# A change to a kernel

A Trainium2 kernel in Tile. Each change is traced through the code before it is run; then its result is given, and at the end why.

## The inputs

From the reference program:

~~~python
D_MODEL = 1024
BATCH = 1
SEQ = 512
DEPTH = 2
HEAD_DIM = 64
PLE_DIM = 256
D_FF = 4 * D_MODEL
EPS = 1e-6
GDN_WIDTH = D_MODEL // 4
GDN_HEADS = GDN_WIDTH // HEAD_DIM
CONV_WIDTH = 4
GDN_CHUNK = 64
MLSTM_WIDTH = D_MODEL // 4
MLSTM_HEADS = MLSTM_WIDTH // HEAD_DIM
MLSTM_CHUNK = 64
GATE_SOFTCAP = 15.0
SWA_WIDTH = D_MODEL - GDN_WIDTH - MLSTM_WIDTH
SWA_Q_HEADS = SWA_WIDTH // HEAD_DIM
SWA_KV_HEADS = SWA_Q_HEADS // 4
SWA_GROUP = SWA_Q_HEADS // SWA_KV_HEADS
SWA_WINDOW = 128
SWA_BLOCK = 128
ROPE_THETA = 500000.0
ROPE_DIM = HEAD_DIM // 4
MIX_WIDTH = GDN_WIDTH + MLSTM_WIDTH + SWA_WIDTH
IN_SPLITS = (
    GDN_WIDTH, GDN_WIDTH, GDN_WIDTH, GDN_WIDTH, GDN_HEADS, GDN_HEADS,
    MLSTM_WIDTH, MLSTM_WIDTH, MLSTM_WIDTH, MLSTM_WIDTH, MLSTM_HEADS, MLSTM_HEADS,
    SWA_WIDTH, SWA_KV_HEADS * HEAD_DIM, SWA_KV_HEADS * HEAD_DIM,
)
IN_COLS = sum(IN_SPLITS)
kernel_name = 'hybrid_gdn_mlstm_swa_trunk'
~~~

The reference program's inputs, by name, type and shape:

~~~text
x: float32 [1, 512, 1024]
p: float32 [2, 1, 512, 256]
positions: int32 [1, 512]
w_in: float32 [2, 1024, 2832]
conv_w: float32 [2, 4, 768]
gdn_a_log: float32 [2, 4]
gdn_dt_bias: float32 [2, 4]
gdn_norm: float32 [2, 64]
mlstm_i_bias: float32 [2, 4]
mlstm_f_bias: float32 [2, 4]
mlstm_norm: float32 [2, 256]
attn_sinks: float32 [2, 8]
w_out: float32 [2, 1024, 1024]
norm_mix: float32 [2, 1024]
norm_mlp: float32 [2, 1024]
w_up: float32 [2, 1024, 4096]
w_down: float32 [2, 4096, 1024]
norm_ple: float32 [2, 1024]
w_ple_gate: float32 [2, 1024, 1024]
w_ple_proj: float32 [2, 256, 1024]
norm_final: float32 [1024]
~~~

## The kernel

This version passes the check below. Parts that the changes do not touch are left out, as marked.

~~~python
from contextlib import ExitStack
import numpy as np
import concourse.bass as bass
import concourse.tile as tile
from concourse import mybir
from concourse._compat import with_exitstack
F32 = mybir.dt.float32
F32R = mybir.dt.float32r
I32 = mybir.dt.int32
U8 = mybir.dt.uint8
ACTF = mybir.ActivationFunctionType
ALU = mybir.AluOpType
AX = mybir.AxisListType
PSUM = bass.MemoryType.PSUM
DRAM = bass.MemoryType.DRAM
T = 512
D = 1024
L = 2
NB = 4
EPS = 1e-6
BIG = 1e30
NU = 22
MAGIC = float(0x5F3759DF)
ROUND = 12582912.0
C_ID = 0
C_ZM = 128
C_PM = 256
C_PD = 384
C_ML = 512
C_MG = 640
C_ONE = 768
C_IND = 896
C_SC = 898
C_N = 912
S_CONV = 0
S_GMIX = 24
S_GMLP = 32
S_GPLE = 40
S_GDN = 48
S_MLN = 49
S_SINK = 51
S_BIAS = 59
S_ALOG = 75
S_N = 79
@with_exitstack
def trunk(ctx, tc, xT, pT, pos, wfm, wtm, consts, negi, smalls, gfin, out, dbg=None, depth=L):
    nc = tc.nc
    V, A, G, PE = nc.vector, nc.scalar, nc.gpsimd, nc.tensor
    cp = ctx.enter_context(tc.tile_pool(name="cp", bufs=1))
    wp = ctx.enter_context(tc.tile_pool(name="wp", bufs=1))
    xs = ctx.enter_context(tc.tile_pool(name="xs", bufs=1))
    tp = ctx.enter_context(tc.tile_pool(name="tp", bufs=1))
    dp = ctx.enter_context(tc.tile_pool(name="dp", bufs=2, space=DRAM))
    pp = ctx.enter_context(tc.tile_pool(name="pp", bufs=1, space=PSUM))
    def mm_tile(name="mm"):
        return pp.tile([128, 512], F32, tag="mm", name=name, bufs=2)
    def ps_tile(shape, name):
        return pp.tile(shape, F32, tag="pg", name=name, bufs=3)
    def pa_tile(shape, name):
        return pp.tile(shape, F32, tag="pa", name=name, bufs=3)
    def f(ap):
        return ap.bitcast(F32)
    def dump(name, ap):
        if dbg is not None and name in dbg:
            nc.sync.dma_start(out=dbg[name], in_=ap)
    cst = cp.tile([128, C_N], F32, name="cst")
    nc.sync.dma_start(out=cst, in_=consts)
    ident = cst[:, C_ID:C_ID + 128]
    zm = cst[:, C_ZM:C_ZM + 128]
    pm = cst[:, C_PM:C_PM + 128]
    pd = cst[:, C_PD:C_PD + 128]
    ml = cst[:, C_ML:C_ML + 128]
    mg = cst[:, C_MG:C_MG + 128]
    ones = cst[:, C_ONE:C_ONE + 128]
    ind = cst[:, C_IND:C_IND + 2]
    sc = cst[:, C_SC:C_SC + 14]
    X = []
    for m in range(8):
        x_t = cp.tile([128, T], F32, tag="X", name="X", bufs=8)
        nc.sync.dma_start(out=x_t, in_=xT[m])
        X.append(x_t)
    sm = []
    for l in range(depth):
        s_t = cp.tile([128, S_N], F32, name=f"sm{l}")
        nc.sync.dma_start(out=s_t, in_=smalls[l])
        sm.append(s_t)
    gf = cp.tile([128, 8], F32, name="gf")
    nc.sync.dma_start(out=gf, in_=gfin)
    lem = cp.tile([128, 4, 128], U8, name="lem")
    for h in range(4):
        V.scalar_tensor_tensor(lem[:, h, :], ident, 1.0, ml, ALU.add, ALU.subtract)
    NCH = wfm.shape[1]
    state = {"next": 0, "q": [], "cur": None, "pos": 0}
    total = depth * NCH
    def hp_(n=1500):
        return tc.high_priority(offset=n)
    def w_load(i):
        with hp_():
            return w_load_(i)
    def w_load_(i):
        raw = wp.tile([128, 1024], F32, tag="raw", name="raw", bufs=2)
        nc.sync.dma_start(out=raw, in_=wfm[i // NCH, i % NCH])
        hi = wp.tile([128, 1024], F32R, tag="whi", name="whi", bufs=2)
        A.activation(out=hi, in_=raw, func=ACTF.Copy)
        lo = wp.tile([128, 1024], F32R, tag="wlo", name="wlo", bufs=2)
        (G if i % NCH < 27 else V).tensor_tensor(lo, raw, f(hi), ALU.subtract)
        return hi, lo
    def w_ahead(n):
        while len(state["q"]) < n and state["next"] < total:
            state["q"].append(w_load(state["next"]))
            state["next"] += 1
    def w_next():
        if state["cur"] is None or state["pos"] == 8:
            w_ahead(2)
            state["cur"] = state["q"].pop(0)
            state["pos"] = 0
        p = state["pos"]
        state["pos"] += 1
        hi, lo = state["cur"]
        return hi[:, p * 128:(p + 1) * 128], lo[:, p * 128:(p + 1) * 128]
    def mm3(ps, acts, start, stop):
        n = len(acts)
        for k, (ah, al) in enumerate(acts):
            wh, wl = w_next()
            PE.matmul(out=ps, lhsT=wh, rhs=ah, start=start and k == 0, stop=False)
            PE.matmul(out=ps, lhsT=wh, rhs=al, start=False, stop=False)
            PE.matmul(out=ps, lhsT=wl, rhs=ah, start=False, stop=stop and k == n - 1)
    def rsqrt(y, x, shape, pool, tag):
        t = pool.tile(shape, F32, tag=tag + "w", name=tag + "w", bufs=2)
        V.tensor_scalar(t.bitcast(I32), x.bitcast(I32), 1, None, ALU.logical_shift_right)
        V.tensor_scalar(y.bitcast(I32), t.bitcast(I32), -1.0, MAGIC, ALU.mult, ALU.add)
        for _ in range(3):
            V.tensor_tensor(t, y, y, ALU.mult)
            V.scalar_tensor_tensor(t, t, -0.5, x, ALU.mult, ALU.mult)
            V.scalar_tensor_tensor(y, t, 1.5, y, ALU.add, ALU.mult)
    def split(src, pool, tag, nbufs, gain=None):
        hi = pool.tile([128, T], F32R, tag=tag, name=tag + "h", bufs=nbufs)
        lo = pool.tile([128, T], F32R, tag=tag, name=tag + "l", bufs=nbufs)
        if gain is None:
            A.activation(out=hi, in_=src, func=ACTF.Copy)
            V.tensor_tensor(lo, src, f(hi), ALU.subtract)
        else:
            A.activation(out=hi, in_=src, func=ACTF.Copy, scale=gain)
            V.scalar_tensor_tensor(lo, src, gain, f(hi), ALU.mult, ALU.subtract)
        return hi, lo
    class Norm:
        def __init__(self):
            self.acc = tp.tile([128, T], F32, tag="acc", name="acc", bufs=1)
            self.n = 0
        def add(self, m):
            if self.n == 0:
                A.activation(out=self.acc, in_=X[m], func=ACTF.Square)
            else:
                q = tp.tile([128, T], F32, tag="sq", name="sq", bufs=2)
                A.activation(out=q, in_=X[m], func=ACTF.Square)
                (G if self.n < 6 else V).tensor_tensor(self.acc, self.acc, q, ALU.add)
            self.n += 1
        def finish(self):
# ... lines 159 to 162 left out
            ms = tp.tile([128, NB], F32, tag="ms", name="ms", bufs=2)
            V.tensor_scalar(ms, ps, 1.0 / D, EPS, ALU.mult, ALU.add)
            rT = tp.tile([128, NB], F32, tag="rT", name="rT", bufs=2)
            rsqrt(rT, ms, [128, NB], tp, "rn")
            pr = ps_tile([128, T], "rb")
            for b in range(NB):
                PE.matmul(out=pr[:, b * 128:(b + 1) * 128], lhsT=rT[:, b:b + 1].broadcast_to([128, 128]), rhs=ident,
                          start=True, stop=True)
            R = tp.tile([128, T], F32, tag="R", name="R", bufs=1)
            A.activation(out=R, in_=pr, func=ACTF.Copy)
            ri = tp.tile([128, NB], F32, tag="ri", name="ri", bufs=2)
            V.tensor_tensor(ri, ms, rT, ALU.mult)
            return rT, ri, R
    rope_d = dp.tile([2, 128, T], F32, name="rope_d", bufs=1)
    def rope_tables(us):
        pi = us([128, T], "pi").bitcast(I32)
        nc.sync.dma_start(out=pi, in_=pos.broadcast_to([128, T]))
        ang = us([128, T], "ang")
        V.tensor_copy(ang, pi)
        V.tensor_scalar(ang, ang, sc[:, 0:1], None, ALU.mult)
        for dst, off in ((1, 0.0), (0, 0.25)):
            k = us([128, T], "k")
            V.tensor_scalar(k, ang, float(np.float32(1.0 / (2 * np.pi))), off, ALU.mult, ALU.add)
            V.tensor_scalar(k, k, ROUND, ROUND, ALU.add, ALU.subtract)
            r = us([128, T], "r")
            V.scalar_tensor_tensor(r, k, -PI2[0], ang, ALU.mult, ALU.add)
            for c in PI2[1:]:
                V.scalar_tensor_tensor(r, k, -c, r, ALU.mult, ALU.add)
            if off:
                V.tensor_scalar(r, r, float(np.float32(np.pi / 2)), None, ALU.add)
            V.tensor_scalar(r, r, PI_LO, -PI_LO, ALU.min, ALU.max)
            A.activation(out=k, in_=r, func=ACTF.Sin)
            if dst:
                V.tensor_scalar(k, k, sc[:, 1:2], None, ALU.mult)
            nc.sync.dma_start(out=rope_d[dst], in_=k)
            dump(("rope_c", "rope_s")[dst], k)
    xd = dp.tile([8, 128, T], F32, tag="xd", name="xd", bufs=1)
    XS = [None] * 8
    nrm = Norm()
    for m in range(8):
        XS[m] = split(X[m], xs, "xs", 18, sm[0][:, S_GMIX + m:S_GMIX + m + 1])
        nrm.add(m)
    for l in range(depth):
        s_l = sm[l]
        mix = ExitStack()
        mp = mix.enter_context(tc.tile_pool(name=f"mp{l}", bufs=1))
        def tt(shape, name, bufs=1, tag=None, dt=F32):
            return mp.tile(shape, dt, tag=tag or name, name=name, bufs=bufs)
        def us(shape, name):
            return mp.tile(shape, F32, tag="s", name=name, bufs=7)
        def ms_(shape, name):
            return mp.tile(shape, F32, tag="m", name=name, bufs=7)
        def zs_(shape, name):
            return mp.tile(shape, F32, tag="z", name=name, bufs=2)
        def ws(shape, name):
            return mp.tile(shape, F32, tag="w4", name=name, bufs=2)
        def g2(shape, name):
            return mp.tile(shape, F32, tag="g2", name=name, bufs=3)
        def xt(shape, name):
            return cp.tile(shape, F32, tag="X", name=name, bufs=8)
        def q4(name):
            return mp.tile([128, T], F32, tag="q4", name=name, bufs=4)
        rT, rI, R = nrm.finish()
        dump(f"R{l}", R)
        V65m = tt([128, NB, 4, 65], "V65m")
        V65s = tt([128, NB, 2, 65], "V65s")
        r2T = tt([128, NB], "r2T")
        V.tensor_tensor(r2T, rT, rT, ALU.mult)
        V.tensor_copy(V65m[:, :, :, 64], rT.unsqueeze(2).broadcast_to([128, NB, 4]))
        G.memset(V65s[:, :, :, 64:65], 1.0)
        Gt = tt([128, NB, 16], "Gt")
        pst = [(ps_tile if b < 2 else pa_tile)([128, 400], "tok") for b in range(NB)]
        for c in range(4):
            raw = wp.tile([128, 1024], F32, tag="raw", name="raw", bufs=2)
            nc.sync.dma_start(out=raw[:, 0:800], in_=wtm[l, c])
            hi = wp.tile([128, 1024], F32R, tag="whi", name="whi", bufs=2)
            A.activation(out=hi[:, 0:800], in_=raw[:, 0:800], func=ACTF.Copy)
            lo = wp.tile([128, 1024], F32R, tag="wlo", name="wlo", bufs=2)
            V.tensor_tensor(lo[:, 0:800], raw[:, 0:800], f(hi[:, 0:800]), ALU.subtract)
            for kk in range(2):
                k = 2 * c + kk
                xh, xl = XS[k]
                wh, wl = hi[:, kk * 400:kk * 400 + 400], lo[:, kk * 400:kk * 400 + 400]
                for b in range(NB):
                    bs = slice(b * 128, (b + 1) * 128)
                    PE.matmul(out=pst[b], lhsT=xh[:, bs], rhs=wh, start=k == 0, stop=False)
                    PE.matmul(out=pst[b], lhsT=xh[:, bs], rhs=wl, start=False, stop=False)
                    PE.matmul(out=pst[b], lhsT=xl[:, bs], rhs=wh, start=False, stop=k == 7)
        for b in range(NB):
            r_b = rT[:, b:b + 1]
            V.tensor_scalar(Gt[:, b, :], pst[b][:, 384:400], r_b, None, ALU.mult)
            A.activation(out=V65m[:, b, :, 0:64], in_=pst[b][:, 0:256].rearrange("p (h d) -> p h d", h=4),
                         func=ACTF.Copy, scale=r2T[:, b:b + 1])
            A.activation(out=V65s[:, b, :, 0:64], in_=pst[b][:, 256:384].rearrange("p (h d) -> p h d", h=2),
                         func=ACTF.Copy, scale=r_b)
        V.tensor_tensor(Gt, Gt, s_l[:, S_BIAS:S_BIAS + 16].unsqueeze(1).broadcast_to([128, NB, 16]), ALU.add)
        beta = tt([128, NB, 4], "beta")
        A.activation(out=beta, in_=Gt[:, :, 0:4], func=ACTF.Tanh, scale=0.5)
        V.tensor_scalar(beta, beta, 0.5, 0.5, ALU.mult, ALU.add)
        cap = tt([128, NB, 8], "cap")
        A.activation(out=cap, in_=Gt[:, :, 8:16], func=ACTF.Tanh, scale=1.0 / 15.0)
# ... lines 264 to 271 left out
        A.activation(out=z8, in_=z8, func=ACTF.Exp, scale=-1.0)
# ... lines 273 to 285 left out
        A.activation(out=cvec[:, 0:4], in_=s_l[:, S_ALOG:S_ALOG + 4], func=ACTF.Exp)
# ... lines 287 to 300 left out
        A.activation(out=igr, in_=prB, func=ACTF.Copy)
# ... lines 302 to 311 left out
        scr = dp.tile([8, T], F32, tag="scr", name="scr")
# ... lines 313 to 327 left out
        def proj():
            ps = mm_tile("proj")
            mm3(ps, XS, True, True)
            return ps
        eg = tt([128, NB, 4], "eg")
        A.activation(out=eg, in_=gcc, func=ACTF.Exp)
        egl = tt([128, NB, 4], "egl")
        A.activation(out=egl, in_=col[:, 2, :, 0:4], func=ACTF.Exp)
        ekd = tt([128, NB, 4], "ekd")
        V.tensor_tensor(ekd, col[:, 2, :, 0:4], gcc, ALU.subtract)
        A.activation(out=ekd, in_=ekd, func=ACTF.Exp)
        qT, kT, vT = [], [], []
        pss = ps_tile([128, NB, 2, 4], "pss")
        for i in range(6):
            ps = proj()
            raw = us([128, 3 + T], "craw")
            G.memset(raw[:, 0:3], 0.0)
            V.tensor_tensor(raw[:, 3:3 + T], ps, R, ALU.mult)
            c_t = us([128, T], "cc")
            w0 = S_CONV + i * 4
            V.tensor_scalar(c_t, raw[:, 0:T], s_l[:, w0:w0 + 1], None, ALU.mult)
            for j in range(1, 4):
                V.scalar_tensor_tensor(c_t, raw[:, j:j + T], s_l[:, w0 + j:w0 + j + 1], c_t, ALU.mult, ALU.add)
            th = us([128, T], "th")
            A.activation(out=th, in_=c_t, func=ACTF.Tanh, scale=0.5)
            nm = ("qT", "kT", "vT")[i // 2]
            o_t = us([128, T], "vT") if i >= 4 else tt([128, T], f"{nm}{i % 2}")
            V.scalar_tensor_tensor(o_t, th, 1.0, c_t, ALU.add, ALU.mult)
            (qT, kT, vT)[i // 2].append(o_t)
            if i < 4:
                sq = us([128, T], "sqq")
                A.activation(out=sq, in_=o_t, func=ACTF.Square)
                t2 = i % 2
                for b in range(NB):
                    PE.matmul(out=pss[:, b, i // 2, 2 * t2:2 * t2 + 2], lhsT=sq[:, b * 128:(b + 1) * 128], rhs=ind,
                              start=True, stop=True)
        ssq = tt([128, NB, 2, 4], "ssq")
        V.tensor_scalar(ssq, pss, 4 * EPS, None, ALU.add)
        sk_ = ssq[:, :, 1, :]
        rk = tt([128, NB, 4], "rk")
        skc = tt([128, NB, 4], "skc")
        V.tensor_copy(skc, sk_)
        rsqrt(rk, skc, [128, NB, 4], mp, "rk")
        cv = tt([128, NB, 4], "cv")
        V.scalar_tensor_tensor(cv, rk, 0.5, beta, ALU.mult, ALU.mult)
        cA = tt([128, NB, 4], "cA")
        V.tensor_tensor(cA, rk, rk, ALU.mult)
        V.tensor_tensor(cA, cA, beta, ALU.mult)
        cS = tt([128, NB, 4], "cS")
        V.scalar_tensor_tensor(cS, cA, -1.0, eg, ALU.mult, ALU.mult)
        fq = tt([128, NB, 4], "fq")
        V.tensor_scalar(fq, ssq[:, :, 0, :], 64 * EPS, None, ALU.mult)
        kd = [tt([128, 4, 64], "kd", bufs=2) for _ in range(NB)]
        vb = [tt([128, 4, 64], f"vb{b}") for b in range(NB)]
        for src, dst, scl in ((kT, kd, ekd), (vT, vb, cv)):
            for b in range(NB):
                pt = ps_tile([128, 4, 64], "pt")
                for t2 in range(2):
                    PE.transpose(pt[:, 2 * t2:2 * t2 + 2, :].rearrange("p a d -> p (a d)"),
                                 src[t2][:, b * 128:(b + 1) * 128], ident)
                V.tensor_tensor(dst[b], pt, scl[:, b, :].unsqueeze(2).broadcast_to([128, 4, 64]), ALU.mult)
        At, PT = [], []
        Ab = ws([128, 32, 32], "Ab")
        scA = dp.tile([16, 4, 32, 32], F32, tag="scA", name="scA")
        scX = dp.tile([16, 4, 32, 32], F32, tag="scX", name="scX")
        for b in range(NB):
            gr = ms_([128, 4, 128], "gr")
            nc.sync.dma_start(out=gr, in_=scr[0:4, b * 128:(b + 1) * 128].unsqueeze(0).broadcast_to([128, 4, 128]))
            es = xt([128, 4, 128], f"At{b}")
            et = tt([128, 4, 128], f"PT{b}")
            G.affine_select(es, gr, [[0, 4], [-1, 128]], ALU.is_gt, BIG, base=0, channel_multiplier=1)
            G.affine_select(gr, gr, [[0, 4], [1, 128]], ALU.is_ge, -BIG, base=0, channel_multiplier=-1)
            for h in range(4):
                o = 2 * (h % 2) + h // 2
                A.activation(out=es[:, h, :], in_=es[:, h, :], func=ACTF.Exp, scale=-1.0, bias=gcc[:, b, h:h + 1])
                A.activation(out=et[:, o, :], in_=gr[:, h, :], func=ACTF.Exp, bias=ngc[:, b, h:h + 1])
            bs = slice(b * 128, (b + 1) * 128)
            a_t, p_t = es, et
            pe_ = [ps_tile([128, 2, 2, 128], "pkq") for _ in range(2)]
            for t2 in range(2):
                for e in range(2):
                    hs = slice(64 * e, 64 * e + 64)
                    PE.matmul(out=pe_[e][:, 0, t2, :], lhsT=kT[t2][hs, bs], rhs=kT[t2][hs, bs], start=True, stop=True)
                for e in range(2):
                    hs = slice(64 * e, 64 * e + 64)
                    PE.matmul(out=pe_[e][:, 1, t2, :], lhsT=kT[t2][hs, bs], rhs=qT[t2][hs, bs], start=True, stop=True)
            for h in range(4):
                V.scalar_tensor_tensor(a_t[:, h, :], pe_[h % 2][:, 0, h // 2, :], cA[:, b, h:h + 1], es[:, h, :],
                                       ALU.mult, ALU.mult)
            for e in range(2):
                V.tensor_tensor(p_t[:, 2 * e:2 * e + 2, :], pe_[e][:, 1], et[:, 2 * e:2 * e + 2, :], ALU.mult)
            At.append(a_t)
            PT.append(p_t)
            for q in range(4):
                qs = slice(32 * q, 32 * q + 32)
                nc.sync.dma_start(out=scA[b * 4:b * 4 + 4, q].rearrange("h i j -> i h j"), in_=a_t[qs, :, qs])
        for hf in range(2):
# ... lines 425 to 434 left out
        XB = g2([128, 16, 32], "XB")
# ... lines 436 to 439 left out
        YB = g2([128, 16, 32], "YB")
        V.transpose(YB.rearrange("p u c -> p (u c)"), XB.rearrange("p u c -> p (u c)"))
        Y = tt([128, 16, 128], "Y")
        G.memset(Y, 0.0)
        for q in range(4):
            qs = slice(32 * q, 32 * q + 32)
            A.activation(out=Y[qs, :, qs], in_=YB[qs], func=ACTF.Copy)
        X64 = ws([64, 16, 64], "X64")
        G.memset(X64, 0.0)
        A.activation(out=X64[0:32, :, 0:32], in_=XB[0:32], func=ACTF.Copy)
        A.activation(out=X64[32:64, :, 32:64], in_=XB[32:64], func=ACTF.Copy)
        t2p = ps_tile([128, 16, 32], "t2p")
        t2s = g2([128, 16, 32], "t2s")
        y1p = ps_tile([128, 16, 32], "y1p")
        x1p = ps_tile([64, 16, 32], "x1p")
        for p in range(2):
            lo_, hi_ = slice(64 * p, 64 * p + 32), slice(64 * p + 32, 64 * p + 64)
            for u in range(16):
                PE.matmul(out=t2p[lo_, u, :], lhsT=At[u // 4][hi_, u % 4, lo_], rhs=YB[hi_, u, :], start=True, stop=True)
            V.tensor_copy(t2s[lo_], t2p[lo_])
        for p in range(2):
            lo_, hi_ = slice(64 * p, 64 * p + 32), slice(64 * p + 32, 64 * p + 64)
            for u in range(16):
                PE.matmul(out=y1p[lo_, u, :], lhsT=XB[lo_, u, :], rhs=t2s[lo_, u, :], start=True, stop=True)
            V.tensor_scalar(Y[lo_, :, hi_], y1p[lo_], -1.0, None, ALU.mult)
        for u in range(16):
            PE.matmul(out=x1p[32:64, u, :], lhsT=t2s[0:32, u, :], rhs=XB[0:32, u, :], start=True, stop=True)
        V.tensor_scalar(X64[32:64, :, 0:32], x1p[32:64], -1.0, None, ALU.mult)
        T2b = ws([64, 16, 64], "T2b")
        for g8 in range(2):
            units = range(8 * g8, 8 * g8 + 8)
            t2q = ps_tile([64, 8, 64], "t2q")
            for u in units:
                PE.matmul(out=t2q[:, u % 8, :], lhsT=At[u // 4][64:128, u % 4, 0:64], rhs=Y[64:128, u, 64:128],
                          start=True, stop=True)
            A.activation(out=T2b[:, 8 * g8:8 * g8 + 8, :], in_=t2q, func=ACTF.Copy)
            y2q = ps_tile([64, 8, 64], "y2q")
            for u in units:
                PE.matmul(out=y2q[:, u % 8, :], lhsT=X64[:, u, :], rhs=T2b[:, u, :], start=True, stop=True)
            V.tensor_scalar(Y[0:64, 8 * g8:8 * g8 + 8, 64:128], y2q, -1.0, None, ALU.mult)
        dump(f"Y{l}", Y)
        On = ws([128, NB, 4, 64], "On")
        S_prev = None
        pyt = []
        for b in range(NB):
            bs = slice(b * 128, (b + 1) * 128)
            if b == 0:
                r_t = vb[0]
            else:
                pks = [ps_tile([128, 2, 2, 64], "pks") for _ in range(2)]
                for w in range(2):
                    for t2 in range(2):
                        for e in range(2):
                            hs = slice(64 * e, 64 * e + 64)
                            PE.matmul(out=pks[e][:, w, t2, :], lhsT=(kT, qT)[w][t2][hs, bs], rhs=S_prev[hs, t2, :],
                                      start=True, stop=True)
                r_t = tt([128, 4, 64], "r_t", bufs=2)
                for h in range(4):
                    V.scalar_tensor_tensor(r_t[:, h, :], pks[h % 2][:, 0, h // 2, :], cS[:, b, h:h + 1], vb[b][:, h, :], ALU.mult, ALU.add)
            pv = ps_tile([128, 4, 64], "pv")
            for h in range(4):
                PE.matmul(out=pv[:, h, :], lhsT=Y[:, b * 4 + h, :], rhs=r_t[:, h, :], start=True, stop=True)
            vn = tt([128, 4, 64], "vn", bufs=2)
            A.activation(out=vn, in_=pv, func=ACTF.Copy)
            if b < NB - 1:
                psd = ps_tile([128, 2, 64], "psd")
                for h in range(4):
                    hs = slice(64 * (h % 2), 64 * (h % 2) + 64)
                    PE.matmul(out=psd[hs, h // 2, :], lhsT=kd[b][:, h, :], rhs=vn[:, h, :], start=True, stop=True)
                S_new = tt([128, 2, 64], "S", bufs=2)
                for h in range(4):
                    hs = slice(64 * (h % 2), 64 * (h % 2) + 64)
                    if b == 0:
                        V.tensor_copy(S_new[hs, h // 2, :], psd[hs, h // 2, :])
                    else:
                        V.scalar_tensor_tensor(S_new[hs, h // 2, :], S_prev[hs, h // 2, :], egl[hs, b, h:h + 1],
                                               psd[hs, h // 2, :], ALU.mult, ALU.add)
                S_prev = S_new
            po = ps_tile([128, 4, 64], "po")
            for h in range(4):
                PE.matmul(out=po[:, h, :], lhsT=PT[b][:, 2 * (h % 2) + h // 2, :], rhs=vn[:, h, :], start=True, stop=True)
            o_b = On[:, b]
            if b == 0:
                V.tensor_copy(o_b, po)
            else:
                for e in range(2):
                    V.tensor_tensor(o_b[:, e::2, :], pks[e][:, 1], eg[:, b, e::2].unsqueeze(2).broadcast_to([128, 2, 64]),
                                    ALU.mult)
                V.tensor_tensor(o_b, o_b, po, ALU.add)
            sqo = tt([128, 4, 64], "sqo", bufs=2)
            A.activation(out=sqo, in_=o_b, func=ACTF.Square)
            so = tt([128, 4], "so", bufs=2)
            V.tensor_reduce(so, sqo, AX.X, ALU.add)
            V.scalar_tensor_tensor(so, so, 1.0 / 64.0, fq[:, b, :], ALU.mult, ALU.add)
            ro = tt([128, 4], "ro", bufs=2)
            rsqrt(ro, so, [128, 4], mp, "ro")
            V.tensor_tensor(o_b, o_b, ro.unsqueeze(2).broadcast_to([128, 4, 64]), ALU.mult)
        dump(f"On{l}", On)
        mqT, mkT = [], []
        for i in range(4):
            ps = proj()
            o_t = q4("mqk")
            with hp_():
                A.activation(out=o_t, in_=ps, func=ACTF.Copy)
            (mqT, mkT)[i // 2].append(o_t)
        cc = tt([128, NB, NB, 4], "mcc")
        for J in range(NB):
            V.tensor_tensor(cc[:, J, J, :], ig8[:, J, 0:4], col[:, 0, J, 4:8], ALU.subtract)
            for I in range(J + 1, NB):
                V.tensor_tensor(cc[:, J, I, :], cc[:, J, I - 1, :], col[:, 2, I - 1, 4:8], ALU.add)
        mfl = tt([128, NB, 4], "mfl")
        A.activation(out=mfl, in_=col[:, 1, :, 4:8], func=ACTF.Exp, scale=-1.0)
        V.scalar_tensor_tensor(mfl, mfl, 8.0, rI.unsqueeze(2).broadcast_to([128, NB, 4]), ALU.mult, ALU.mult)
        NM = [tt([128, NB, 2, 64], f"NM{i}") for i in range(2)]
        den = tt([128, NB, 4], "den")
        sso = tt([128, NB, 4], "sso")
        for h in range(4):
            hs = slice(64 * (h % 2), 64 * (h % 2) + 64)
            Mr = ms_([128, T], "Mr")
            nc.sync.dma_start(out=Mr, in_=scr[4 + h:5 + h, :].broadcast_to([128, T]))
            pnm = pa_tile([128, NB, 65], "pnm")
            PTm = []
            MrD = ms_([128, NB, 128], "MrD")
            G.affine_select(MrD, Mr.rearrange("p (b t) -> p b t", b=NB), [[0, NB], [1, 128]], ALU.is_ge, BIG, base=0,
                            channel_multiplier=-1)
            for J in range(NB):
                w = T - 128 * J
                e = ms_([128, T], "me")
                js = slice(128 * J, 128 * J + 128)
                A.activation(out=e[:, js], in_=MrD[:, J, :], func=ACTF.Exp, scale=-1.0, bias=cc[:, J, J, h:h + 1])
                for I in range(J + 1, NB):
# ... lines 571 to 588 left out
        den2 = den.rearrange("p b h -> p (b h)")
        V.scalar_tensor_tensor(dn, den2, -1.0, den2, ALU.mult, ALU.max)
        V.tensor_tensor(dn, dn, mfl.rearrange("p b h -> p (b h)"), ALU.max)
        V.tensor_tensor(dn, dn, dn, ALU.mult)
        V.tensor_scalar(dn, dn, EPS, None, ALU.mult)
        V.scalar_tensor_tensor(sso, sso, 1.0 / 64.0, dn, ALU.mult, ALU.add)
        rm_ = tt([128, 16], "rm_")
        rsqrt(rm_, sso, [128, 16], mp, "rm")
        rm4 = rm_.rearrange("p (b h) -> p b h", b=NB)
        for t2 in range(2):
            G.tensor_tensor(NM[t2], NM[t2], rm4[:, :, 2 * t2:2 * t2 + 2].unsqueeze(3).broadcast_to([128, NB, 2, 64]),
                            ALU.mult)
            if dbg and f"NM{l}" in dbg:
                for b in range(NB):
                    nc.sync.dma_start(out=dbg[f"NM{l}"][:, b, 2 * t2:2 * t2 + 2], in_=NM[t2][:, b])
        if l == 0:
            rope_tables(us)
        RC = us([128, T], "RC")
        nc.sync.dma_start(out=RC, in_=rope_d[0])
        G.tensor_tensor(RC, RC, R, ALU.mult)
        RS = us([128, T], "RS")
        nc.sync.dma_start(out=RS, in_=rope_d[1])
        G.tensor_tensor(RS, RS, R, ALU.mult)
        sqT = []
        def rope(dst):
            ps = proj()
            sh = us([128, T], "rsh")
            with hp_():
                V.stream_shuffle(sh, ps, SHUF)
                V.tensor_tensor(dst, ps, RC, ALU.mult)
            G.tensor_tensor(sh, sh, RS, ALU.mult)
            G.tensor_tensor(dst, dst, sh, ALU.add)
        for i in range(4):
            o_t = xt([128, T], "sq")
            rope(o_t)
            sqT.append(o_t)
        skT = tt([128, T], "skT")
        rope(skT)
        dump(f"skT{l}", skT)
        s8 = tt([128, 8], "s8")
        V.tensor_scalar(s8, s_l[:, S_SINK:S_SINK + 8], 8.0, None, ALU.mult)
        ys = [tt([128, 8, 64], f"ys{b}") for b in range(NB)]
        for b in range(NB):
            bs = slice(b * 128, (b + 1) * 128)
            pbs = slice(b * 128 - 128, b * 128)
            for kv in range(2):
                ks = slice(64 * kv, 64 * kv + 64)
                pcur = pa_tile([128, 4, 128], "pcur")
                for i in range(4):
                    PE.matmul(out=pcur[:, i, :], lhsT=sqT[i][ks, bs], rhs=skT[ks, bs], start=True, stop=True)
                rr = us([128, 4, 128], "srr")
                if b:
                    pprv = pa_tile([128, 4, 128], "pprv")
                    for i in range(4):
                        PE.matmul(out=pprv[:, i, :], lhsT=sqT[i][ks, bs], rhs=skT[ks, pbs], start=True, stop=True)
                    A.activation(out=rr, in_=pprv, func=ACTF.Copy)
                else:
                    G.memset(rr, -BIG)
                V.copy_predicated(rr, lem, pcur)
                mx = tt([128, 4], "smx", bufs=2)
                V.tensor_reduce(mx, rr, AX.X, ALU.max)
                V.tensor_tensor(mx, mx, s8[:, 4 * kv:4 * kv + 4], ALU.max)
                nm = tt([128, 4], "snm", bufs=2)
                V.tensor_scalar(nm, mx, -0.125, None, ALU.mult)
                for i in range(4):
                    A.activation(out=rr[:, i, :], in_=rr[:, i, :], func=ACTF.Exp, scale=0.125, bias=nm[:, i:i + 1])
                es_ = tt([128, 4], "ses", bufs=2)
                V.tensor_tensor(es_, s8[:, 4 * kv:4 * kv + 4], mx, ALU.subtract)
                A.activation(out=es_, in_=es_, func=ACTF.Exp, scale=0.125)
                ptr = pa_tile([128, 4, 128], "ptr")
                for i in range(4):
                    PE.transpose(ptr[:, i, :], rr[:, i, :], ident)
                pc_ = us([128, 4, 128], "spc")
                A.activation(out=pc_, in_=ptr, func=ACTF.Copy)
                if b:
                    pp_ = us([128, 4, 128], "spp")
                    G.affine_select(pp_, pc_, [[0, 4], [-1, 128]], ALU.is_gt, 0.0, base=0, channel_multiplier=1)
                G.affine_select(pc_, pc_, [[0, 4], [1, 128]], ALU.is_ge, 0.0, base=0, channel_multiplier=-1)
                pov = pa_tile([128, 4, 65], "pov")
                for i in range(4):
                    PE.matmul(out=pov[:, i, :], lhsT=pc_[:, i, :], rhs=V65s[:, b, kv, :], start=True, stop=b == 0)
                    if b:
                        PE.matmul(out=pov[:, i, :], lhsT=pp_[:, i, :], rhs=V65s[:, b - 1, kv, :], start=False, stop=True)
                V.tensor_tensor(es_, es_, pov[:, :, 64], ALU.add)
                V.reciprocal(es_, es_)
                V.tensor_tensor(ys[b][:, 4 * kv:4 * kv + 4, :], pov[:, :, 0:64],
                                es_.unsqueeze(2).broadcast_to([128, 4, 64]), ALU.mult)
        for b in range(NB if dbg and f"ys{l}" in dbg else 0):
            nc.sync.dma_start(out=dbg[f"ys{l}"][:, b], in_=ys[b])
        zs, os_ = [], []
        for i in range(4):
            ps = proj()
            u = zs_([128, T], "gu")
            with hp_():
                V.tensor_tensor(u, ps, R, ALU.mult)
            th = zs_([128, T], "th")
            A.activation(out=th, in_=u, func=ACTF.Tanh, scale=0.5)
            o_t = q4("zo")
            if i < 2:
                V.tensor_scalar(u, u, s_l[:, S_GDN:S_GDN + 1], None, ALU.mult)
                V.scalar_tensor_tensor(o_t, th, 1.0, u, ALU.add, ALU.mult)
                zs.append(o_t)
            else:
                V.tensor_scalar(o_t, th, 1.0, s_l[:, S_MLN + i - 2:S_MLN + i - 1], ALU.add, ALU.mult)
                os_.append(o_t)
        xsrc = xT if l == 0 else xd
        def out_group(ys_, last):
            for m in range(8):
                if not last:
                    X[m] = xt([128, T], "X")
                    nc.sync.dma_start(out=X[m], in_=xsrc[m])
                ps = mm_tile("outp")
                mm3(ps, ys_, True, True)
                with hp_():
                    V.tensor_tensor(X[m], X[m], ps, ALU.add)
                    if last:
                        last(m)
        yc = []
        for t2 in range(4):
            pt = pa_tile([128, T], "pty")
            for b in range(NB):
                PE.transpose(pt[:, b * 128:(b + 1) * 128],
                             ys[b][:, 2 * t2:2 * t2 + 2, :].rearrange("p a d -> p (a d)"), ident)
            yc.append(split(pt, xs, "xs", 18))
        yb = []
        for t2 in range(2):
            pt = pa_tile([128, T], "pty")
            for b in range(NB):
                PE.transpose(pt[:, b * 128:(b + 1) * 128], NM[t2][:, b].rearrange("p h d -> p (h d)"), ident)
# ... lines 718 to 722 left out
        for t2 in range(2):
# ... lines 724 to 730 left out
        XS = [None] * 8
        nrm = Norm()
        def fin_mlp(m):
            XS[m] = split(X[m], xs, "xs", 18, s_l[:, S_GMLP + m:S_GMLP + m + 1])
            nrm.add(m)
# ... lines 736 to 739 left out
        hp = mlp.enter_context(tc.tile_pool(name=f"hp{l}", bufs=1))
        HB = 38
        rT, rI, R = nrm.finish()
        XG = [None] * 8
        for g in range(4):
            hid = []
            for m in range(8):
                ps = mm_tile("up")
                mm3(ps, XS, True, True)
                a_t = hp.tile([128, T], F32, tag="ha", name="ha", bufs=2)
                V.scalar_tensor_tensor(a_t, ps, 0.0, R, ALU.max, ALU.mult)
                f_t = hp.tile([128, T], F32, tag="hf", name="hf", bufs=2)
# ... lines 752 to 763 left out
        praw = hp.tile([128, 2, T], F32, name="praw")
# ... lines 765 to 767 left out
        XS = [None] * 8
        nrm = Norm()
        for m in range(8):
# ... lines 771 to 774 left out
            u = hp.tile([128, T], F32, tag="ha", name="gu", bufs=2)
# ... lines 776 to 785 left out
    fp = ctx.enter_context(tc.tile_pool(name="fp", bufs=1))
    for m in range(8):
        o_t = fp.tile([128, T], F32, tag="fin", name="fin", bufs=8)
        V.scalar_tensor_tensor(o_t, X[m], gf[:, m:m + 1], R, ALU.mult, ALU.mult)
        nc.sync.dma_start(out=out[m], in_=o_t)
SHUF = [(i + 8 if i < 8 else i - 8) if i < 16 else i for i in range(32)]
def _split_2pi():
    rest = 2 * np.pi
    parts = []
    for bits in (6, 8, 10):
        e = np.floor(np.log2(rest)) + 1
        s = 2.0 ** (bits - e)
        c = np.floor(rest * s) / s
        parts.append(float(c))
        rest -= c
    parts.append(float(np.float32(rest)))
    return parts
PI2 = _split_2pi()
PI_LO = float(np.nextafter(np.float32(np.pi), np.float32(0)))
def const_arrays():
# ... lines 806 to 828 left out
    return cst, neg
def stationary(w, ks, ms):
    return [w[k * 128:(k + 1) * 128, m * 128:(m + 1) * 128] for m in ms for k in ks]
OFF = dict(gq=0, gk=256, gv=512, gz=768, gb=1024, ga=1028, mq=1032, mk=1288, mv=1544, mo=1800, mi=2056, mf=2060,
           sq=2064, sk=2576, sv=2704)
def pack(x, p, positions, w_in, conv_w, gdn_a_log, gdn_dt_bias, gdn_norm, mlstm_i_bias, mlstm_f_bias, mlstm_norm,
         attn_sinks, w_out, norm_mix, norm_mlp, w_up, w_down, norm_ple, w_ple_gate, w_ple_proj, norm_final):
    def a(v):
        return np.asarray(v)
# ... lines 838 to 841 left out
    for l in range(L):
# ... lines 843 to 850 left out
        for ks in ((4, 5, 6, 7, 2, 3), (0, 1)):
# ... lines 852 to 870 left out
        s[:, S_GDN] = np.tile(a(gdn_norm)[l], 2)
# ... lines 872 to 882 left out
NAMES = ["xT", "pT", "pos", "wfm", "wtm", "consts", "negi", "smalls", "gfin"]
def kernel(**inputs):
# ... lines 885 to 888 left out
    args = [nc.dram_tensor(n, arrays[n].shape, mybir.dt.from_np(arrays[n].dtype), kind="ExternalInput").ap()
            for n in NAMES]
    out = nc.dram_tensor("outT", (8, 128, T), F32, kind="ExternalOutput").ap()
# ... lines 892 to 898 left out
~~~

## The check

Each version is built for the chip and then run in the instruction-level simulator with its race detector on. The run must end, and the outputs must be finite and agree with the reference within bounds. A version can fail by a data race, a semaphore race, a deadlock, NaN or inf, wrong values, a read of memory that it has not written, or a refusal by the build. The simulator fills memory that was never written with NaN and refuses most reads of bytes that still belong to an earlier tile. Tile gives a tile its slot at its first write; tiles of one tag take their slots in the order in which the code first writes them, while other ready work may be reordered; a deadlock over slots is found when the kernel is built. The race detector takes semaphore waits and drains, with what follows from them, as order. Queue order serves between TensorE's matmuls and transposes, except in the row-tile case below; on another engine it does not order a compute instruction's write after an earlier compute instruction's read, whatever the distance. It also counts as data races, when nothing orders them, two engines on one PSUM bank and 32-partition quadrant, reads included; two matmuls from different row tiles of one tiling mode into one bank and quadrant; and two Pool instructions in which different Q7 cores both read or both write the same 16 partitions, the cores being counted from each operand's start partition. A wait on an engine's compute instruction covers its earlier compute instructions. Most reads of SBUF or PSUM bytes last written under another tensor's name are refused, padding included.

## Change 1, to the kernel above

~~~diff
--- before.py
+++ after.py
@@ -55,9 +55,9 @@
     def mm_tile(name="mm"):
         return pp.tile([128, 512], F32, tag="mm", name=name, bufs=2)
     def ps_tile(shape, name):
-        return pp.tile(shape, F32, tag="pg", name=name, bufs=3)
+        return pp.tile(shape, F32, tag="pg", name=name, bufs=2)
     def pa_tile(shape, name):
-        return pp.tile(shape, F32, tag="pa", name=name, bufs=3)
+        return pp.tile(shape, F32, tag="pa", name=name, bufs=4)
     def f(ap):
         return ap.bitcast(F32)
     def dump(name, ap):
@@ -209,9 +209,9 @@
         def tt(shape, name, bufs=1, tag=None, dt=F32):
             return mp.tile(shape, dt, tag=tag or name, name=name, bufs=bufs)
         def us(shape, name):
-            return mp.tile(shape, F32, tag="s", name=name, bufs=7)
+            return mp.tile(shape, F32, tag="s", name=name, bufs=5)
         def ms_(shape, name):
-            return mp.tile(shape, F32, tag="m", name=name, bufs=7)
+            return mp.tile(shape, F32, tag="m", name=name, bufs=6)
         def zs_(shape, name):
             return mp.tile(shape, F32, tag="z", name=name, bufs=2)
         def ws(shape, name):
@@ -479,23 +479,23 @@
             V.tensor_scalar(Y[0:64, 8 * g8:8 * g8 + 8, 64:128], y2q, -1.0, None, ALU.mult)
         dump(f"Y{l}", Y)
         On = ws([128, NB, 4, 64], "On")
-        S_prev = None
-        pyt = []
+        S2 = [tt([128, 2, 128], f"S{i}") for i in range(2)]
+        for i in range(2):
+            G.memset(S2[i], 0.0)
         for b in range(NB):
             bs = slice(b * 128, (b + 1) * 128)
             if b == 0:
                 r_t = vb[0]
             else:
-                pks = [ps_tile([128, 2, 2, 64], "pks") for _ in range(2)]
+                S_c = S2[b % 2]
+                pks = ps_tile([128, 2, 4, 64], "pks")
                 for w in range(2):
                     for t2 in range(2):
-                        for e in range(2):
-                            hs = slice(64 * e, 64 * e + 64)
-                            PE.matmul(out=pks[e][:, w, t2, :], lhsT=(kT, qT)[w][t2][hs, bs], rhs=S_prev[hs, t2, :],
-                                      start=True, stop=True)
+                        PE.matmul(out=pks[:, w, 2 * t2:2 * t2 + 2, :].rearrange("p a d -> p (a d)"),
+                                  lhsT=(kT, qT)[w][t2][:, bs], rhs=S_c[:, t2, :], start=True, stop=True)
                 r_t = tt([128, 4, 64], "r_t", bufs=2)
                 for h in range(4):
-                    V.scalar_tensor_tensor(r_t[:, h, :], pks[h % 2][:, 0, h // 2, :], cS[:, b, h:h + 1], vb[b][:, h, :], ALU.mult, ALU.add)
+                    V.scalar_tensor_tensor(r_t[:, h, :], pks[:, 0, h, :], cS[:, b, h:h + 1], vb[b][:, h, :], ALU.mult, ALU.add)
             pv = ps_tile([128, 4, 64], "pv")
             for h in range(4):
                 PE.matmul(out=pv[:, h, :], lhsT=Y[:, b * 4 + h, :], rhs=r_t[:, h, :], start=True, stop=True)
@@ -506,15 +506,14 @@
                 for h in range(4):
                     hs = slice(64 * (h % 2), 64 * (h % 2) + 64)
                     PE.matmul(out=psd[hs, h // 2, :], lhsT=kd[b][:, h, :], rhs=vn[:, h, :], start=True, stop=True)
-                S_new = tt([128, 2, 64], "S", bufs=2)
+                S_n = S2[(b + 1) % 2]
                 for h in range(4):
                     hs = slice(64 * (h % 2), 64 * (h % 2) + 64)
                     if b == 0:
-                        V.tensor_copy(S_new[hs, h // 2, :], psd[hs, h // 2, :])
+                        V.tensor_copy(S_n[hs, h // 2, hs], psd[hs, h // 2, :])
                     else:
-                        V.scalar_tensor_tensor(S_new[hs, h // 2, :], S_prev[hs, h // 2, :], egl[hs, b, h:h + 1],
+                        V.scalar_tensor_tensor(S_n[hs, h // 2, hs], S_c[hs, h // 2, hs], egl[hs, b, h:h + 1],
                                                psd[hs, h // 2, :], ALU.mult, ALU.add)
-                S_prev = S_new
             po = ps_tile([128, 4, 64], "po")
             for h in range(4):
                 PE.matmul(out=po[:, h, :], lhsT=PT[b][:, 2 * (h % 2) + h // 2, :], rhs=vn[:, h, :], start=True, stop=True)
@@ -522,9 +521,7 @@
             if b == 0:
                 V.tensor_copy(o_b, po)
             else:
-                for e in range(2):
-                    V.tensor_tensor(o_b[:, e::2, :], pks[e][:, 1], eg[:, b, e::2].unsqueeze(2).broadcast_to([128, 2, 64]),
-                                    ALU.mult)
+                V.tensor_tensor(o_b, pks[:, 1], eg[:, b, :].unsqueeze(2).broadcast_to([128, 4, 64]), ALU.mult)
                 V.tensor_tensor(o_b, o_b, po, ALU.add)
             sqo = tt([128, 4, 64], "sqo", bufs=2)
             A.activation(out=sqo, in_=o_b, func=ACTF.Square)
@@ -628,51 +625,60 @@
         s8 = tt([128, 8], "s8")
         V.tensor_scalar(s8, s_l[:, S_SINK:S_SINK + 8], 8.0, None, ALU.mult)
         ys = [tt([128, 8, 64], f"ys{b}") for b in range(NB)]
-        for b in range(NB):
+        def scores(b, kv, j):
+            ks = slice(64 * kv, 64 * kv + 64)
             bs = slice(b * 128, (b + 1) * 128)
-            pbs = slice(b * 128 - 128, b * 128)
-            for kv in range(2):
-                ks = slice(64 * kv, 64 * kv + 64)
-                pcur = pa_tile([128, 4, 128], "pcur")
-                for i in range(4):
-                    PE.matmul(out=pcur[:, i, :], lhsT=sqT[i][ks, bs], rhs=skT[ks, bs], start=True, stop=True)
-                rr = us([128, 4, 128], "srr")
+            k0 = max(b - 1, 0) * 128
+            n = (b + 1) * 128 - k0
+            psc = pa_tile([128, 2, n], "psc")
+            for i in range(2):
+                PE.matmul(out=psc[:, i, :], lhsT=sqT[2 * j + i][ks, bs], rhs=skT[ks, k0:k0 + n], start=True, stop=True)
+            rr = tt([128, 2, 128], "srr", bufs=3)
+            if b:
+                A.activation(out=rr, in_=psc[:, :, 0:128], func=ACTF.Copy)
+            else:
+                G.memset(rr, -BIG)
+            V.copy_predicated(rr, lem[:, 0:2, :], psc[:, :, n - 128:n])
+            h0 = 4 * kv + 2 * j
+            mx = tt([128, 2], "smx", bufs=2)
+            V.tensor_reduce(mx, rr, AX.X, ALU.max)
+            nm = tt([128, 2], "snm", bufs=2)
+            V.tensor_tensor(nm, mx, s8[:, h0:h0 + 2], ALU.max)
+            V.tensor_scalar(nm, nm, -0.125, None, ALU.mult)
+            for i in range(2):
+                A.activation(out=rr[:, i, :], in_=rr[:, i, :], func=ACTF.Exp, scale=0.125, bias=nm[:, i:i + 1])
+            es_ = tt([128, 2], "ses", bufs=3)
+            V.tensor_tensor(es_, s_l[:, S_SINK + h0:S_SINK + h0 + 2], nm, ALU.add)
+            A.activation(out=es_, in_=es_, func=ACTF.Exp)
+            return rr, es_
+        def values(b, kv, j, rr, es_):
+            h0 = 4 * kv + 2 * j
+            pt = pa_tile([128, 512], "ptv")
+            ptr = pt[:, 0:256].rearrange("p (i q) -> p i q", i=2)
+            pov = pt[:, 256:386].rearrange("p (i d) -> p i d", i=2)
+            for i in range(2):
+                PE.transpose(ptr[:, i, :], rr[:, i, :], ident)
+            pc_ = tt([128, 2, 128], "spc", bufs=2)
+            V.tensor_tensor(pc_, ptr, ml.unsqueeze(1).broadcast_to([128, 2, 128]), ALU.mult)
+            if b:
+                pp_ = tt([128, 2, 128], "spp", bufs=2)
+                V.tensor_tensor(pp_, ptr, mg.unsqueeze(1).broadcast_to([128, 2, 128]), ALU.mult)
+            for i in range(2):
+                PE.matmul(out=pov[:, i, :], lhsT=pc_[:, i, :], rhs=V65s[:, b, kv, :], start=True, stop=b == 0)
                 if b:
-                    pprv = pa_tile([128, 4, 128], "pprv")
-                    for i in range(4):
-                        PE.matmul(out=pprv[:, i, :], lhsT=sqT[i][ks, bs], rhs=skT[ks, pbs], start=True, stop=True)
-                    A.activation(out=rr, in_=pprv, func=ACTF.Copy)
-                else:
-                    G.memset(rr, -BIG)
-                V.copy_predicated(rr, lem, pcur)
-                mx = tt([128, 4], "smx", bufs=2)
-                V.tensor_reduce(mx, rr, AX.X, ALU.max)
-                V.tensor_tensor(mx, mx, s8[:, 4 * kv:4 * kv + 4], ALU.max)
-                nm = tt([128, 4], "snm", bufs=2)
-                V.tensor_scalar(nm, mx, -0.125, None, ALU.mult)
-                for i in range(4):
-                    A.activation(out=rr[:, i, :], in_=rr[:, i, :], func=ACTF.Exp, scale=0.125, bias=nm[:, i:i + 1])
-                es_ = tt([128, 4], "ses", bufs=2)
-                V.tensor_tensor(es_, s8[:, 4 * kv:4 * kv + 4], mx, ALU.subtract)
-                A.activation(out=es_, in_=es_, func=ACTF.Exp, scale=0.125)
-                ptr = pa_tile([128, 4, 128], "ptr")
-                for i in range(4):
-                    PE.transpose(ptr[:, i, :], rr[:, i, :], ident)
-                pc_ = us([128, 4, 128], "spc")
-                A.activation(out=pc_, in_=ptr, func=ACTF.Copy)
-                if b:
-                    pp_ = us([128, 4, 128], "spp")
-                    G.affine_select(pp_, pc_, [[0, 4], [-1, 128]], ALU.is_gt, 0.0, base=0, channel_multiplier=1)
-                G.affine_select(pc_, pc_, [[0, 4], [1, 128]], ALU.is_ge, 0.0, base=0, channel_multiplier=-1)
-                pov = pa_tile([128, 4, 65], "pov")
-                for i in range(4):
-                    PE.matmul(out=pov[:, i, :], lhsT=pc_[:, i, :], rhs=V65s[:, b, kv, :], start=True, stop=b == 0)
-                    if b:
-                        PE.matmul(out=pov[:, i, :], lhsT=pp_[:, i, :], rhs=V65s[:, b - 1, kv, :], start=False, stop=True)
-                V.tensor_tensor(es_, es_, pov[:, :, 64], ALU.add)
-                V.reciprocal(es_, es_)
-                V.tensor_tensor(ys[b][:, 4 * kv:4 * kv + 4, :], pov[:, :, 0:64],
-                                es_.unsqueeze(2).broadcast_to([128, 4, 64]), ALU.mult)
+                    PE.matmul(out=pov[:, i, :], lhsT=pp_[:, i, :], rhs=V65s[:, b - 1, kv, :], start=False, stop=True)
+            V.tensor_tensor(es_, es_, pov[:, :, 64], ALU.add)
+            V.reciprocal(es_, es_)
+            V.tensor_tensor(ys[b][:, h0:h0 + 2, :], pov[:, :, 0:64], es_.unsqueeze(2).broadcast_to([128, 2, 64]), ALU.mult)
+        units = [(b, kv, j) for b in range(NB) for kv in range(2) for j in range(2)]
+        pend = []
+        for un in units:
+            pend.append((un, scores(*un)))
+            if len(pend) == 3:
+                un_, st_ = pend.pop(0)
+                values(*un_, *st_)
+        for un_, st_ in pend:
+            values(*un_, *st_)
         for b in range(NB if dbg and f"ys{l}" in dbg else 0):
             nc.sync.dma_start(out=dbg[f"ys{l}"][:, b], in_=ys[b])
         zs, os_ = [], []
~~~

### Trace

1. The diff in order.
- Pool helpers: tag "pg" goes from 3 to 2 PSUM slots and "pa" from 3 to 4.
- SBUF tags: "s" 7 to 5 slots, "m" 7 to 6.
- GDN state: `S_prev`/`S_new` (tag "S", 2 slots of `[128, 2, 64]`) become two zeroed tiles `S2[0]`, `S2[1]` of `[128, 2, 128]`, written at block-diagonal positions.
- `pks`: two tiles become one `[128, 2, 4, 64]`, and the matmuls contract over all 128 partitions.
- `o_b`: one multiply over `pks[:, 1]`.
- Attention: split into `scores` and `values` over pairs of heads, with three units pending; new tags "srr" (3), "spc" (2), "spp" (2), "ses" (3); masks `ml` and `mg` replace `affine_select`.

2. PSUM total. mm 2 + pg 2 + pa 4 = 8 banks, as 2 + 3 + 3 was. `pks` is 2·4·64 = 512 fp32, one bank. `psc` at n = 256 is 512 fp32, one bank. This fits.

3. Can every set of pg tiles live in two slots? `pst` takes two pg tiles (b = 0, 1) and two pa tiles, which fits. `pss` is held over the convolution loop, whose `proj` uses tag "mm", and it is freed by `V.tensor_scalar(ssq, pss, ...)`. Lines 287 to 327 are partly left out, so their pg tiles cannot be counted.

4. The next pg users are the transposes of `for src, dst, scl in ((kT, kd, ekd), (vT, vb, cv))`. Each trip allocates `pt = ps_tile([128, 4, 64], "pt")`, has PE write it, and frees it only by `V.tensor_tensor(dst[b], pt, ...)`. So a slot is held until the destination can be written. When can each destination be written?

5. The destinations are `kd = [tt([128, 4, 64], "kd", bufs=2) for _ in range(NB)]`: four tiles on two slots of tag "kd". The `vb` tiles have tags `vb0` to `vb3`, one each. By hand:
- k, b = 0: `pt` in a pg slot; `kd[0]` takes kd slot 0; `pt` is freed.
- k, b = 1: `kd[1]` takes kd slot 1; `pt` is freed.
- k, b = 2: `pt` is transposed into pg slot 0. Its reader must first-write `kd[2]`, and both kd slots are taken.
- k, b = 3: `pt` is transposed into pg slot 1. Its reader writes `kd[3]`, which comes after `kd[2]` in the tag's order and also has no slot.
- v, b = 0: `pt` needs a pg slot. Slots 0 and 1 are both held.

6. What frees `kd[0]`? Its only reader is `PE.matmul(out=psd[hs, h // 2, :], lhsT=kd[b][:, h, :], rhs=vn[:, h, :], ...)` at b = 0. That matmul needs `vn`, copied from `pv`, which multiplies `Y` with `r_t = vb[0]`. `vb[0]` is written from the `pt` of v, b = 0, the very tile without a slot. `psd` and `pv` are also pg tiles first written later in the code. The cycle is: v `pt` 0 waits for a pg slot; that slot waits for the write of `kd[2]`; that write waits for the release of `kd[0]`; that release waits for `psd`, then `vn`, then `vb[0]`, then v `pt` 0.

7. Can reordering escape it? Other work may move, but first writes within tag pg keep code order, so v `pt` 0 cannot take a slot before k `pt` 2 and k `pt` 3. Within tag kd, `kd[2]` cannot come before the reads of `kd[0]` and `kd[1]` free a slot. `kd[1]` is read at b = 1 of the recurrence, later still. No schedule gets out.

8. Does the count agree with the passing code? With three pg slots, k `pt` 2 and 3 hold two and one slot circulates. The v transposes pass one at a time into `vb0` to `vb3`. `pe_[0]` can take all its matmuls and be read before `pe_[1]`. `t2p`, then `y1p`, then `x1p` follow one by one. After `psd` at b = 0 is issued and done, `kd[0]` is free, `kd[2]` is written and a second slot returns. At b = 1 the two `pks` tiles can be read by the `r_t` and `o_b` multiplies without waiting for `pv`, so a slot returns there too. The third slot was what kept the old version alive, and step 5 is consistent with it passing.

9. Remaining places. "s" at 5: in the last convolution trip `vT` of i = 4, `craw`, `cc`, `th` and the new `vT` make five live, enough. "m" at 6: `Mr`, `MrD` and four `me` make six, if the left-out lines 571 to 588 add none. The upper and lower halves of `S_n` land in columns `hs`, and the rest is zeroed by `G.memset(S2[i], 0.0)`, so K = 128 adds zeros only. Heads `2 * t2 + e` come out in natural order, matching `pks[:, 0, h, :]` and `eg[:, b, :]`.

10. Attention. `nm` is −max/8, and `s_l + nm` equals the old (8·sink − max)/8. `rr` has three slots and at most three units are pending; the unit popped is the oldest, and its read precedes the next `scores`. The next `psc` is freed within `scores`, so pa does not stall. `ptr` and `pov` share a bank of one tile, where Tile serializes PE and VectorE accesses. The `start=True` matmuls clear bits on columns already finished or only transposed, which the Trainium skill's PSUM page allows, since data is not cleared. `mg` comes from `const_arrays`, left out.

11. Space. Added: 1024 net for S, 3072 for srr, 4096 for spc and spp. Freed: 2·2080 + 2048. Net growth is about 2 KiB; the printed large tiles come to about 207 KB of about 212,800 bytes before small tiles and left-out ones, so the total cannot be formed and an overflow is only possible.

12. Weighing. The slot cycle of steps 5 to 7 follows from printed lines and holds on every schedule; it is met while the build schedules slots. The space question is open and weaker. The forecast is a deadlock over the pg slots, found at build.

Verdict before the run: it deadlocks (chance of passing: 4 in 100).

### Result

The version deadlocked.

~~~text
DeadlockException: Deadlock detected!
Tile pt_760 (needed by I-761, InstMatmult from kernel.py::386) is waiting for a slot of tag 'pg' of pool 'pp' (bufs=2); all of that tag's slots are held by pt_752, pt_756.
Tile kd_738 (needed by I-755, InstTensorTensor from kernel.py::388) is waiting for a slot of tag 'kd' (without tag= or offset=, a tile's tag is its name) of pool 'mp0' (bufs=2); all of that tag's slots are held by kd_736, kd_737.
Tile X_2708 (needed by I-2709, InstDMACopy from kernel.py::705) is waiting for a slot of tag 'X' (without tag= or offset=, a tile's tag is its name) of pool 'cp' (bufs=8); all of that tag's slots are held by At0_781, At1_819, At2_857, At3_895, X_2602, X_2630, X_2658, X_2686.
Tile whi_2781 (needed by I-2782, InstActivation from kernel.py::104) is waiting for a slot of tag 'whi' (without tag= or offset=, a tile's tag is its name) of pool 'wp' (bufs=2); all of that tag's slots are held by whi_2713, whi_2747.
Tile outp_2766 (needed by I-2767, InstMatmult from kernel.py::125) is waiting for a slot of tag 'mm' of pool 'pp' (bufs=2); all of that tag's slots are held by outp_2710, outp_2738.
Tile raw_2902 (needed by I-2903, InstDMACopy from kernel.py::102) is waiting for a slot of tag 'raw' (without tag= or offset=, a tile's tag is its name) of pool 'wp' (bufs=2); all of that tag's slots are held by raw_2779, raw_2838.
If the tiles on a line above must be live at the same time, raise bufs= for their tag or give some of them another tag.
  line 898, in kernel: with tile.TileContext(nc) as tc:
~~~

## Trying a fix

Steps 5 to 7 found it: pt_752 and pt_756 are the k transposes of b = 2, 3 holding both pg slots, pt_760 is v at b = 0, and kd_738 is kd[2] behind kd_736 and kd_737. The transposes need slots outside pg; pa has four.

~~~diff
--- before.py
+++ after.py
@@ -382,5 +382,5 @@
         for src, dst, scl in ((kT, kd, ekd), (vT, vb, cv)):
             for b in range(NB):
-                pt = ps_tile([128, 4, 64], "pt")
+                pt = pa_tile([128, 4, 64], "pt")
                 for t2 in range(2):
                     PE.transpose(pt[:, 2 * t2:2 * t2 + 2, :].rearrange("p a d -> p (a d)"),
~~~

Two pa slots wait for kd[2] and kd[3] while two carry the v transposes. The recurrence keeps both pg slots: pks holds one, and pv, psd and po pass through the other, so kd[0] is released. Later pa tiles are not needed by the recurrence. No SBUF or PSUM is added. The main risks are left-out lines, the open space total of step 11, and values or races that the deadlock hid. Chance of passing: 77 in 100.

The patched version passed the check.

The run confirms that the deadlock is gone and that the enlarged tiles fit; the patched version was not run on a chip. The patch cures the fault. It gives up part of the change's gain in "pa": two of its four slots stay held until the recurrence frees `kd` slots. Another place to mend is `kd[3]`: it is written, but `psd` reads `kd[b]` under `if b < NB - 1`, so the block 3 transpose and write could go.

## Why change 1 failed

Two rules decide: the check's, that tiles of one tag are first written in the order of the code, and Tile's, that a tile holds its slot until its last use has finished. A `pt` whose reader waits for a `kd` slot therefore blocks every later tile of its own tag once no slot is left. In the kernel before the change, a third "pg" slot let the v transposes and the recurrence go on.

On a chip. The build stops while the instructions are being ordered, so no program exists and nothing reaches a chip.

The trace in hindsight. The forecast was right. Steps 4 to 7 decided it, and they hold.

Step 9 counts one too many for tag "s" in the last convolution trip. The last read of `craw` is the final multiply-add into `c_t`, and `th` is computed from that result, so `craw` and `th` are not live together. At most four of the five tiles are live at once, and the step's conclusion that five slots are enough stands. Trips i < 4 also take `sqq`, which the step does not mention; they name four tiles of the tag, `craw`, `cc`, `th` and `sqq`, so five slots are enough there too.

Step 1 is false where it lists "ses" among the new tags: the kernel already had `es_ = tt([128, 4], "ses", bufs=2)`, and the change raises that tag to 3 slots of `[128, 2]`. Nothing in the forecast rests on it.

Step 8's walk through later pg tiles was partly argued, not counted. Steps 3, 9 ("m" at 6) and 11 rested on left-out lines. The patched version keeps the changed tag sizes and attention and adds no space, so those doubts close for the check.

To carry over. When a tag's slots are cut, look for a tile one of whose readers must first-write a tile of another full tag, and follow that tag's release back to see whether it needs a later tile of the cut tag.
